# A change to a kernel

A Trainium2 kernel in raw Bass. Each change is traced through the code before it is run; then its result is given, and at the end why.

## The inputs

From the reference program:

~~~python
D_MODEL = 2048
BATCH = 1
SEQ = 256
DEPTH = 1
DEC_BATCH = 8
DEC_SEQ = 1
PAST_LEN = 2048
PAGE_SIZE = 128
N_META = 16
N_HEADS = 8
DK = D_MODEL // 16
DV = D_MODEL // N_HEADS
D_CONV = D_MODEL
CONV_W = 3
D_FF = 11 * D_MODEL // 4
CHUNK = 128
EPS = 1e-6
D_IN_PROJ = 4 * D_CONV + 2 * N_HEADS * DK + 3 * N_HEADS * DV + 2 * N_HEADS
kernel_name = 'hybrid_shortconv_mlstm_decoder_step'
_drawn_inputs = setup_inputs
def setup_inputs(seed: int = 0) -> dict:
    key = jax.random.key(seed)
    ks = jax.random.split(key, 20)
    def nrm(k, shape, scale):
        return jax.random.normal(k, shape, jnp.float32) * scale
    return {
        'x_prompt': nrm(ks[0], (BATCH, SEQ, D_MODEL), 1.0),
        'x_sample': nrm(ks[1], (DEC_BATCH, DEC_SEQ, D_MODEL), 1.0),
        'state_mlstm_C': nrm(ks[2], (DEPTH, DEC_BATCH, N_HEADS, DK, DV), DK ** -0.5),
        'state_mlstm_n': nrm(ks[3], (DEPTH, DEC_BATCH, N_HEADS, DK), DK ** -0.5),
        'state_mlstm_m': nrm(ks[4], (DEPTH, DEC_BATCH, N_HEADS), 1.0),
        'state_shortconv': nrm(ks[5], (DEPTH, DEC_BATCH, CONV_W - 1, D_CONV), 0.5),
        'state_ffnconv': nrm(ks[6], (DEPTH, DEC_BATCH, CONV_W - 1, 2 * D_FF), 0.5),
        'meta_tokens': nrm(ks[7], (N_META, D_MODEL), 1.0),
        'norm1_g': 1.0 + nrm(ks[8], (DEPTH, D_MODEL), 0.02),
        'w_in': nrm(ks[9], (DEPTH, D_MODEL, D_IN_PROJ), D_MODEL ** -0.5),
        'b_if': jnp.concatenate([nrm(ks[10], (DEPTH, N_HEADS), 0.1),
                                 3.0 + nrm(ks[11], (DEPTH, N_HEADS), 0.5)], axis=-1),
        'w_shortconv': nrm(ks[12], (DEPTH, CONV_W, D_CONV), CONV_W ** -0.5),
        'w_out': nrm(ks[13], (DEPTH, D_MODEL, D_MODEL), D_MODEL ** -0.5),
        'norm2_g': 1.0 + nrm(ks[14], (DEPTH, D_MODEL), 0.02),
        'w_up': nrm(ks[15], (DEPTH, D_MODEL, 2 * D_FF), D_MODEL ** -0.5),
        'w_ffconv': nrm(ks[16], (DEPTH, CONV_W, 2 * D_FF), CONV_W ** -0.5),
        'w_down': nrm(ks[17], (DEPTH, D_FF, D_MODEL), D_FF ** -0.5),
        'norm_f_g': 1.0 + nrm(ks[18], (D_MODEL,), 0.02),
    }
def setup_inputs(seed=0):
    import zlib
    import numpy as np
    out = dict(_drawn_inputs(seed))
    spreads = {}
    factors = {'norm2_g': 2.904, 'norm_f_g': 2.826}
    for name, (base, spread) in spreads.items():
        noise = np.random.default_rng([zlib.crc32(name.encode()), seed]).standard_normal(out[name].shape)
        drawn = base * np.exp(spread * noise) if base else spread * noise
        out[name] = __import__('jax').numpy.asarray(drawn.astype(out[name].dtype))
    for name, factor in factors.items():
        out[name] = (out[name] * factor).astype(out[name].dtype)
    return out
~~~

## The kernel

This version passes the check below. Parts that the changes do not touch are left out, as marked.

~~~python
import numpy as np
import concourse.bass as bass
from concourse import mybir
from contextlib import ExitStack
def hybrid_decoder_step(nc, ins, outs, scratch_rows, scratch_v, scratch_q):
    f32, f32r = mybir.dt.float32, mybir.dt.float32r
    ALU, ACT = mybir.AluOpType, mybir.ActivationFunctionType
    (x_prompt, x_sample, state_C, state_n, state_m, state_sconv, state_fconv, meta, norm1_g,
     w_in, b_if, w_sconv, w_out, norm2_g, w_up, w_fconv, w_down, norm_f_g) = ins
    (y_prompt, y_sample, p_C, p_n, p_m, p_sconv, p_fconv,
     s_C, s_n, s_m, s_sconv, s_fconv) = outs
    P = 128
    D = w_in.shape[1]
    NMETA = meta.shape[0]
    SEQ = x_prompt.shape[1]
    NS = x_sample.shape[0]
    H = state_C.shape[2]
    DK, DV = state_C.shape[3], state_C.shape[4]
    DFF = w_down.shape[1]
    EPS = 1e-6
    KSCALE = DK ** -0.5
    KT = D // P
    FT = DFF // P
    TP = NMETA + SEQ
    NT = TP + NS
    CW = w_sconv.shape[1]
    C0 = NMETA - 2 * (CW - 1)
    M0 = NMETA - (CW - 1)
    NCU = NT - C0
    NM = NT - M0
    PM = TP - M0
    NF = NT - NMETA
    T2 = TP - 2 * P
    TL = NT - 2 * P
    NLAST = CW - 1 + NS
    OU, OC, OB = 0, D, 2 * D
    OQ = 3 * D
    OK = OQ + H * DK
    OV = OK + H * DK
    OO = OV + H * DV
    OIF = OO + H * DV
    OGA = OIF + 2 * H
    OGB = OGA + D
# ... lines 44 to 49 stand in the diff
    HSS = 4
    CH = 2
    FC = FT // CH
    DOWN_UNITS = ((0, 8), (8, 8), (16, FC - 16))
    HEAD_U = 32
    U_B = H * HEAD_U
    U_C = U_B + 2 * KT
    U_CH = 4 * FC + 3 * KT
    S_B = U_B // 2
    S_C = S_B + KT
    S_CH = 2 * FC + KT
# ... lines 61 to 67 left out
    GF = 32
    GR = GF + H
    ctx = ExitStack()
    with ctx:
        def sb(name, shape, dt=f32):
            return ctx.enter_context(nc.sbuf_tensor(name, shape, dt))
        def sem(name):
            return ctx.enter_context(nc.semaphore(name))
        xres = sb("xres", [P, KT, NT])
        xh = sb("xh", [P, KT, NT], f32r)
        xl = sb("xl", [P, KT, NT], f32r)
        w_raw = sb("w_raw", [P, RING, KU * P])
        w_hi = sb("w_hi", [P, RING, KU * P], f32r)
        w_lo = sb("w_lo", [P, RING, KU * P], f32r)
        ident = sb("ident", [P, P])
        ones = sb("ones", [P, P])
# ... lines 84 to 86 left out
        pre_f = sb("pre_f", [P, 2 * FT, NS])
# ... lines 88 to 90 left out
        up_last = sb("up_last", [P, NLAST, 2 * FT])
        acc = sb("acc", [P, NM])
        scn = sb("scn", [P, 2 * P + NS * H])
# ... lines 94 to 99 stand in the diff
        cursor = [0]
        def at(name, shape, dt=f32):
            size = int(np.prod(shape[1:])) * 4
            size = (size + 31) // 32 * 32
            t = nc.alloc_sbuf_tensor_at(name, shape, dt, offset=base + cursor[0])
            cursor[0] += size
            assert cursor[0] <= REGION, (name, cursor[0])
            return t
# ... lines 108 to 152 left out
        x_tok = at("x_tok", [P, 3, D])
        var_rows = at("var_rows", [6 * KT, P])
        wf_rows = at("wf_rows", [2 * FT, CW, P])
        sc_rows = at("sc_rows", [P, 2, P])
        n_rows = at("n_rows", [NS * H, P])
# ... lines 158 to 172 stand in the diff
        cursor[0] = 2 * KT * NM * 4 + 2 * NS * DV * 4 + 22 * 1024
        sq_junk = at("sq_junk", [P, D])
        cursor[0] = 2 * KT * NM * 4 + 2 * NS * DV * 4 + 30 * 1024
        diag = at("diag", [P, 3, P])
# ... lines 177 to 179 left out
        ig = gz[0:H, :]
        bcum = at("bcum", [H, TP])
        a_row = at("a_row", [H, TP])
        a_max = at("a_max", [H, TP])
        m_row = at("m_row", [H, TP])
        pre_exp = at("pre_exp", [H, PM + 3 * NS])
# ... lines 186 to 192 stand in the diff
        sqs = at("sqs", [P, NM])
# ... lines 194 to 202 left out
        gg = at("gg", [P, NF])
# ... lines 204 to 212 stand in the diff
        cursor[0] = hh_b
# ... lines 214 to 219 left out
        bank = [ctx.enter_context(nc.psum_tensor(f"strip{i}", [P, 512], f32)) for i in range(RING)]
        aux = [ctx.enter_context(nc.psum_tensor(f"aux{i}", [P, 512], f32)) for i in range(4)]
        unit_landed = [sem(f"unit_landed{i}") for i in range(RING)]
        hi_done = sem("hi_done")
        lo_done = sem("lo_done")
# ... lines 225 to 231 stand in the diff
        x_turned, x_copied, x_kept, xh_done, xl_done = (
            sem("x_turned"), sem("x_copied"), sem("x_kept"), sem("xh_done"), sem("xl_done"))
        gw_split, gz_done, scale_done, msq_clear, bias_in = (
            sem("gw_split"), sem("gz_done"), sem("scale_done"), sem("msq_clear"), sem("bias_in"))
        ssq_done, ms_done, rms_done, rtok_done, diag_done = (
            sem("ssq_done"), sem("ms_done"), sem("rms_done"), sem("rtok_done"), sem("diag_done"))
# ... lines 238 to 244 stand in the diff
        arg_done, exp_done, masked, g3_done, p_done = (
            sem("arg_done"), sem("exp_done"), sem("masked"), sem("g3_done"), sem("p_done"))
# ... lines 247 to 258 left out
        sq_done, acc_done, x2g_step, acc_clear = (
            sem("sq_done"), sem("acc_done"), sem("x2g_step"), sem("acc_clear"))
        last_turned, last_copied, r2_spread, r2_step, r2_root = (
            sem("last_turned"), sem("last_copied"), sem("r2_spread"), sem("r2_step"), sem("r2_root"))
# ... lines 263 to 268 left out
        last_stored, moved, stored = sem("last_stored"), sem("moved"), sem("stored")
        x_bank = (bank[2], bank[3], aux[2], aux[3])
# ... lines 271 to 273 left out
        def out_of(s):
            return s + 1 + RING
        def col(c, j):
# ... lines 277 to 291 stand in the diff
                             src).then_inc(unit_landed[slot], 16)
            w_in_v = w_in[0].rearrange("(k p) n -> p k n", p=P)
# ... lines 294 to 296 left out
            def load_strip(u, i, view, c):
                for h in range(2):
                    load(u + h, (i + h) % RING, view[:, h * KU:(h + 1) * KU, bass.ds(c, P)], KU)
            def front(n):
# ... lines 301 to 311 stand in the diff
                        load_strip(n * HEAD_U + 8 + 12 * jj + 2 * s, 2 * s, w_in_v, n * DV + o + jj * P)
# ... lines 313 to 340 left out
        def _(g):
            g.memset(ident[:, :], 0.0).then_inc(const_done, 1)
            g.memset(ones[:, :], 1.0).then_inc(const_done, 1)
            g.wait_ge(const_done, 2)
            g.affine_select(out=ident[:, :], in_=ident[:, :], compare_op=ALU.not_equal, fill=1.0,
# ... lines 346 to 359 stand in the diff
                o = c * GF
                g.tensor_scalar(gwh[:, :, o:o + H], gw[:, :, c * H:(c + 1) * H], 1.0, None, ALU.mult)\
                 .then_inc(gw_split, 1)
            g.wait_ge(gw_split, 4)
            for c in (0, 1):
# ... lines 365 to 376 stand in the diff
            g.dma_start(s_fconv[0, :, 0, :], state_fconv[0, :, 1, :]).then_inc(moved, 16)
            g.wait_ge(gz_done, 1)
# ... lines 379 to 387 left out
            for c0, q0, s0, nr, nq in ((0, M0, 0, P, PM), (W1, P, P, P, PM - Q1), (W2, 2 * P, 2 * P, T2, T2)):
                g.affine_select(out=mask[0:nr, c0:c0 + nq], in_=mask[0:nr, c0:c0 + nq], compare_op=ALU.is_ge,
# ... lines 390 to 396 stand in the diff
            g.tensor_tensor(pre_s[:, :, :], scv[:, 0], spread(3 * KT, KT), ALU.mult).then_inc(pre_step, 1)
# ... lines 398 to 413 stand in the diff
                g.tensor_tensor(wsc[:, :], rb[:, R_W:R_W + NS], scale_t[:, :], ALU.mult).then_inc(wsc_done, 1)
                g.tensor_tensor(qkd[:, :, 2], dec, ones[:, 0:NS], ALU.mult).then_inc(qkd_done, 1)
# ... lines 416 to 418 left out
                g.tensor_tensor(qkd[:, :, 1], k_t[:, TP:NT], wsc[:, :], ALU.mult).then_inc(qkd_done, 1)
# ... lines 420 to 425 stand in the diff
                    g.wait_ge(evacuated, out_of(s + 1))
# ... lines 427 to 455 left out
                    g.tensor_tensor(so[:, :], so[:, :], h_t[:, jj, :], ALU.mult).then_inc(b_done, 1)
# ... lines 457 to 463 stand in the diff
            with g.Fori(0, KT) as m:
# ... lines 465 to 482 left out
        def _(act):
            def split_hi(u, slot, n16):
                act.wait_ge(unit_landed[slot], n16)
                act.wait_ge(unit_used, u + 1)
                act.activation(w_hi[:, slot, :], w_raw[:, slot, :], ACT.Copy).then_inc(hi_done, 1)
            def step(n, per, base_u, i):
# ... lines 489 to 502 stand in the diff
            for k in range(KT):
                act.wait_ge(x_turned, k + 1)
                act.activation(xh[:, k, :], x_bank[k % 4][:, 0:NT], ACT.Copy, scale=vecs[:, k:k + 1])\
# ... lines 506 to 536 stand in the diff
                for i in range(8):
                    step(n, HEAD_U, 0, i)
                    if first and i == 4:
                        act.wait_ge(g_step, 3)
# ... lines 541 to 549 stand in the diff
                            act.activation(fct[:, :, :, :].rearrange("p b t f -> p (b t f)")[:, 512 * t:512 * t + 512],
                                           aux[2 + t][:, :], ACT.Copy).then_inc(copied, 1)
# ... lines 552 to 554 left out
                    if first and i == 6:
                        act.wait_ge(s_step, 12)
# ... lines 557 to 566 stand in the diff
                        act.dma_start(c_st[:, :, :].rearrange("p j v -> p (j v)"), state_C_v[n]).then_inc(c_in, 16)
                    if first and i == 7:
# ... lines 569 to 574 left out
            def back(n, first=False, last=False):
                j0 = n * 2
# ... lines 577 to 585 stand in the diff
# ... lines 586 to 644 left out
            with act.Fori(0, KT // 4) as n:
                for q in range(4):
                    step(n, 8, U_B, 2 * q)
                    step(n, 8, U_B, 2 * q + 1)
# ... lines 649 to 654 stand in the diff
             .then_inc(last_copied, 1)
            act.activation(no[:, :], aux[3][0:NS * H, 2 * P:3 * P], ACT.Copy)
# ... lines 657 to 660 left out
            act.dma_start(p_sconv[0, 0].rearrange("t (j p) -> j t p", p=P), co[:, 0:CW - 1, :])\
             .then_inc(last_stored, 16)
            act.dma_start(s_sconv[0, :, CW - 2, :].rearrange("b (j p) -> j b p", p=P), co[:, CW - 1:, :])\
# ... lines 664 to 669 stand in the diff
# ... lines 670 to 681 left out
            for m in range(KT):
                for i in range(3):
# ... lines 684 to 690 stand in the diff
                        act.activation(uo[:, 4 * t:4 * t + w, :].rearrange("f t p -> f (t p)"),
                                       aux[t][0:2 * FT, 0:w * P], ACT.Copy).then_inc(up_copied, 1)
# ... lines 693 to 711 left out
            for h in range(4):
                c = slice(h * D // 4, (h + 1) * D // 4)
                src = yt[:, 1, c] if h < 3 else aux[1][:, :]
# ... lines 715 to 717 left out
# ... lines 718 to 724 stand in the diff
            def split_lo(u, slot):
                v.wait_ge(hi_done, u + 1)
                v.tensor_tensor(w_lo[:, slot, :], w_raw[:, slot, :], w_hi[:, slot, :].bitcast(f32),
                                ALU.subtract).then_inc(lo_done, 1)
# ... lines 729 to 748 left out
            for k in range(KT):
# ... lines 750 to 755 left out
# ... lines 756 to 764 stand in the diff
            v.tensor_scalar(msq[0:TL, 2:3], ssq[0:TL, 2:3], 1.0 / D, EPS, ALU.mult, ALU.add).then_inc(ms_done, 1)
# ... lines 766 to 772 left out
            def front(n, first=False):
                u0 = n * HEAD_U
                s0 = n * 16
                for i in range(8):
                    step(n, HEAD_U, 0, i)
                    if first and i == 3:
                        v.wait_ge(r_spread, 1)
                        v.tensor_copy(rbc[:, :], aux[3][:, 0:NT]).then_inc(r_done, 1)
# ... lines 781 to 787 stand in the diff
                        v.scalar_tensor_tensor(out=gabs[GF:GR, :], in0=gz[GF:GR, :], scalar=-1.0, in1=gz[GF:GR, :],
                                               op0=ALU.mult, op1=ALU.min).then_inc(g_step, 1)
                        take(u0 + 1, 0, q_t[:, :], M0, NM)
                    if first and i == 4:
# ... lines 792 to 799 left out
                        v.wait_ge(s_step, 2)
                        v.tensor_tensor(a_row[:, :], ig[:, 0:TP], bcum[:, :], ALU.subtract).then_inc(s_step, 1)
# ... lines 802 to 821 stand in the diff
                        take(u0 + 3, 1, k_t[:, :], 0, NT)
# ... lines 823 to 1058 left out
        def _(pe):
            def turn(out, in_, k):
                return pe.transpose(out, in_, ident[0:k, 0:k])
            pe.sem_inc(unit_used, RING)
# ... lines 1063 to 1116 stand in the diff
                    for at_k, sm, value in waits:
# ... lines 1118 to 1124 left out
                for k in range(kk):
                    w = slice(k * P, (k + 1) * P)
# ... lines 1127 to 1134 stand in the diff
                    unit(u + h, (i + h) % RING, b, h * KU, KU, rh, rl, c0, c1, h == 0, h == 1, waits)
# ... lines 1136 to 1158 stand in the diff
                        pe.wait_ge(copied, 3)
                        for t in range(8):
                            mm = turn(aux[2 + t // 4][:, (t % 4) * P:(t % 4 + 1) * P], fc_rows[:, t, :], P)
# ... lines 1162 to 1173 left out
            def back(n):
                for s in range(4, 16):
                    wide = (s - 4) % 6 < 2
                    mix_strip(n, s, C0 if wide else M0, NT)
                    if s == 4:
                        pe.wait_ge(evacuated, out_of(n * 16 + 3))
                        for c0, k0, nr, q0, nq in ((0, 0, P, 0, PM), (W1, P, P, Q1, PM - Q1), (W2, 2 * P, T2, Q2, T2)):
                            mm = pe.matmul(aux[0][0:nr, c0:c0 + nq], k_t[:, k0:k0 + nr], q_t[:, q0:q0 + nq],
                                           start=True, stop=True)
                        mm.then_inc(scores_done, 1)
                        for t in range(2):
                            for w in range(2):
                                turn(aux[1][:, t * DV + w * P:t * DV + (w + 1) * P], v_t[:, w, t * P:(t + 1) * P], P)
                            turn(aux[2][:, t * P:(t + 1) * P], k_t[:, t * P:(t + 1) * P], P)
                        for w in range(2):
                            turn(aux[2][0:T2 + NS, (2 + w) * P:(3 + w) * P], v_t[:, w, 2 * P:NT], P)
                        turn(aux[3][0:T2, 0:P], k_t[:, 2 * P:TP], P).then_inc(kv_turned, 1)
                    if s == 5:
                        pe.wait_ge(kv_done, n + 1)
                        pe.wait_ge(qkd_done, n * 3 + 3)
                        turn(aux[3][0:3 * NS, QC:QC + P], qkd[:, :, :].rearrange("p b t -> p (b t)"), P)\
                            .then_inc(qkd_turned, 1)
                    if s == 6:
                        pe.wait_ge(p_done, n + 1)
                        pe.wait_ge(vs_done, n * 2 + 2)
                        for a in range(3):
                            for t, (c0, q0) in enumerate(((0, 0), (W1, Q1), (W2, Q2))):
                                lhs = ones[:, :] if a == 2 else v_tok[:, t, a * P:(a + 1) * P]
                                mm = pe.matmul(aux[a][:, q0:PM], lhs, pt[:, c0:c0 + PM - q0], start=(t == 0), stop=(t == 2))
                        mm.then_inc(num_done, 1)
                        for t in range(3):
                            mm = pe.matmul(aux[3][:, 0:DV + 1], kg[:, t, :], v_tok[:, t, :], start=(t == 0), stop=(t == 2))
                        mm.then_inc(cn_done, 1)
                    if s == 10:
                        pe.wait_ge(qn_done, n + 1)
                        pe.matmul(aux[0][:, PM + 2 * NS:PM + 3 * NS], ones[:, :], qp[:, :], start=True, stop=True)
                        pe.wait_ge(sel_done, 1)
                        pe.wait_ge(sacc_step, (n + 1) * (JG + 1))
                        for w in range(2):
                            mm = pe.matmul(aux[0][:, PM + w * NS:PM + (w + 1) * NS], sacc[:, 0, w * P:(w + 1) * P],
                                           sel[:, :], start=True, stop=True)
                        mm.then_inc(sample_done, 1)
# ... lines 1216 to 1230 left out
            pe.wait_ge(n_step, 2 * H)
# ... lines 1232 to 1240 stand in the diff
                    waits = [(x - k, sm, value) for x, sm, value in need if k <= x < k + kk]
                    if h == 2 and bank_free is not None:
                        waits.append((2,) + bank_free)
# ... lines 1244 to 1252 stand in the diff
                    for q in range(4):
                        up_strip(c, i, q)
# ... lines 1255 to 1315 left out
~~~

## The check

Each version is built for the chip and then run in the instruction-level simulator with its race detector on. The run must end, and the outputs must be finite and agree with the reference within bounds. A version can fail by a data race, a semaphore race, a deadlock, NaN or inf, wrong values, a read of memory that it has not written, or a refusal by the build. The simulator fills memory that was never written with NaN and refuses most reads of bytes that still belong to an earlier tile. The race detector takes semaphore waits and drains, with what follows from them, as order. Queue order serves between TensorE's matmuls and transposes, except in the row-tile case below; on another engine it does not order a compute instruction's write after an earlier compute instruction's read, whatever the distance. It also counts as data races, when nothing orders them, two engines on one PSUM bank and 32-partition quadrant, reads included; two matmuls from different row tiles of one tiling mode into one bank and quadrant; and two Pool instructions in which different Q7 cores both read or both write the same 16 partitions, the cores being counted from each operand's start partition. A wait on an engine's compute instruction covers its earlier compute instructions. Most reads of SBUF or PSUM bytes last written under another tensor's name are refused, padding included.

## Change 1, to the kernel above

~~~diff
--- before.py
+++ after.py
@@ -44,6 +44,7 @@
     GS = P // NS
     JG = DK // GS
     QC = DV + 8
+    PB = 6 * KT + CW * 2 * FT + 8
     KU = 8
     RING = 4
     HST = 5
@@ -94,6 +95,8 @@
         a3 = sb("a3", [P, 3, H])
         scale_t = sb("scale_t", [P, NS])
         sel = sb("sel", [P, NS])
+        m_last = sb("m_last", [H, NS + 1])
+        mo = sb("mo", [NS + 1, H])
         base = (nc.sbuf_base + 31) // 32 * 32
         REGION = (nc.sbuf_usable_end - base - 64) // 32 * 32
         sb("region", [P, REGION // 4])
@@ -158,15 +161,17 @@
         gwh = at("gwh", [P, KT, GR], f32r)
         gwl = at("gwl", [P, KT, GR], f32r)
         b_col = at("b_col", [GR, 1])
+        b_row = at("b_row", [1, GR])
+        m_rows = at("m_rows", [NS, H])
         ssq = at("ssq", [P, 3])
         rms = at("rms", [P, 3])
         msq = at("msq", [P, 3])
         rtok = at("rtok", [P, 3])
         assert cursor[0] <= 2 * KT * NM * 4
         cursor[0] = 2 * KT * NM * 4
+        tmp_f = at("tmp_f", [P, 2 * FT, NS])
+        fct = at("fct", [P, NS, CW - 1, 2 * FT])
         fc_rows = at("fc_rows", [P, 11, P])
-        fct = at("fct", [P, NS, CW - 1, 2 * FT])
-        tmp_f = at("tmp_f", [P, 2 * FT, NS])
         gw = at("gw", [P, KT, 2 * H])
         gex = at("gex", [GR, NT])
         assert cursor[0] <= 2 * KT * NM * 4 + 2 * NS * DV * 4
@@ -186,7 +191,6 @@
         rows = at("rows", [H, RW])
         mp = at("mp", [H, NS])
         lf_m = at("lf_m", [H, NS])
-        m_samp = at("m_samp", [H, NS])
         ones_row = at("ones_row", [H, TP])
         cursor[0] = 2 * KT * NM * 4
         x2s = at("x2s", [P, NM])
@@ -204,9 +208,8 @@
         hid = at("hid", [P, NF])
         x3 = at("x3", [P, 2, NF])
         xg3 = at("xg3", [P, 2, NF])
-        rf = at("rf", [P, 3])
-        rfm = at("rfm", [P, 3])
-        rfr = at("rfr", [P, 3])
+        rfs = at("rfs", [P, 9])
+        rf, rfm, rfr = rfs[:, 0:3], rfs[:, 3:6], rfs[:, 6:9]
         hh_b = cursor[0]
         cursor[0] = 0
         hl = at("hl", [P, FC, NF], f32r)
@@ -225,7 +228,9 @@
         unit_used = sem("unit_used")
         evacuated = sem("evacuated")
         norm_in, params_in, states_in, gates_in = sem("norm_in"), sem("params_in"), sem("states_in"), sem("gates_in")
-        x_in = [sem("x_in0"), sem("x_in1")]
+        x_in = [sem(f"x_in{q}") for q in range(4)]
+        ends_in = sem("ends_in")
+        first_lo, mp_done, bias_done = sem("first_lo"), sem("mp_done"), sem("bias_done")
         fconv_in = sem("fconv_in")
         const_done = sem("const_done")
         norm_turned, params_turned, copied = sem("norm_turned"), sem("params_turned"), sem("copied")
@@ -238,7 +243,7 @@
         r_spread, r_done = sem("r_spread"), sem("r_done")
         f_turned, g_step, g_act = sem("f_turned"), sem("g_step"), sem("g_act")
         s_step, a_turned, a3_done = sem("s_step"), sem("a_turned"), sem("a3_done")
-        rows_done, rows_stored, m_stored, rb_in = sem("rows_done"), sem("rows_stored"), sem("m_stored"), sem("rb_in")
+        rows_done, rows_stored, rb_in = sem("rows_done"), sem("rows_stored"), sem("rb_in")
         pre_step = sem("pre_step")
         c_in, c_stored, vs_stored, vb_in, pc_stored = (
             sem("c_in"), sem("c_stored"), sem("vs_stored"), sem("vb_in"), sem("pc_stored"))
@@ -277,15 +282,14 @@
             return vecs[:, bass.ds(c * KT + j, 1)]
         @block.sync
         def _(sp):
-            x_t = [(0, 0, NMETA, meta), (0, NMETA, P, x_prompt[0, 0:P - NMETA, :]),
+            x_t = [(0, NMETA, P, x_prompt[0, 0:P - NMETA, :]),
                    (1, 0, P, x_prompt[0, P - NMETA:2 * P - NMETA, :]),
-                   (2, 0, T2, x_prompt[0, 2 * P - NMETA:SEQ, :]),
-                   (2, T2, TL, x_sample[:, 0, :])]
+                   (2, 0, T2, x_prompt[0, 2 * P - NMETA:SEQ, :])]
             sp.sem_inc(lo_done, RING)
-            def load_x(h):
+            def load_x(q):
                 for j, a, b, src in x_t:
-                    c = slice(h * D // 2, (h + 1) * D // 2)
-                    sp.dma_start(x_tok[a:b, j, c], src[:, c]).then_inc(x_in[h], 16)
+                    c = slice(q * D // 4, (q + 1) * D // 4)
+                    sp.dma_start(x_tok[a:b, j, c], src[:, c]).then_inc(x_in[q], 16)
             def load(u, slot, src, kk):
                 sp.wait_ge(lo_done, u + 1)
                 sp.dma_start(w_raw[:, slot, 0:kk * P].rearrange("p (k n) -> p k n", k=kk),
@@ -301,11 +305,18 @@
                 for s, c in enumerate((OQ + n * DK, OK + n * DK, OV + n * DV, OV + n * DV + P)):
                     load_strip(n * HEAD_U + 2 * s, 2 * s, w_in_v, c)
             def first_front():
-                for h in range(2):
-                    load_x(h)
-                    load(h, h, w_in_v[:, h * KU:(h + 1) * KU, OQ:OQ + P], KU)
-                for s, c in enumerate((OK, OV, OV + P)):
-                    load_strip(2 * (s + 1), 2 * (s + 1), w_in_v, c)
+                def first_unit(s, h, c):
+                    load(2 * s + h, 2 * s + h, w_in_v[:, h * KU:(h + 1) * KU, c:c + P], KU)
+                load_x(0)
+                first_unit(0, 0, OQ)
+                load_x(1)
+                first_unit(1, 0, OK)
+                load_x(2)
+                load_x(3)
+                first_unit(0, 1, OQ)
+                first_unit(1, 1, OK)
+                for s, c in enumerate((OV, OV + P)):
+                    load_strip(2 * (s + 2), 2 * (s + 2), w_in_v, c)
             def back(n):
                 for jj in range(2):
                     for s, o in enumerate((OU, OC, OB, OGA, OO, OGB)):
@@ -346,14 +357,22 @@
                             base=0, pattern=[[-1, P]], channel_multiplier=1).then_inc(const_done, 1)
             g.memset(acc[:, :], 0.0).then_inc(const_done, 1)
             g.memset(msq[:, :], 1.0).then_inc(msq_clear, 1)
-            g.memset(b_col[:, :], 0.0).then_inc(const_done, 1)
+            g.memset(b_row[:, :], 0.0).then_inc(const_done, 1)
             g.memset(a3[:, :, :], 0.0).then_inc(const_done, 1)
             g.memset(ones_row[:, :], 1.0).then_inc(const_done, 1)
             g.memset(gwh[:, :, :].bitcast(f32), 0.0).then_inc(gw_split, 1)
             g.memset(gwl[:, :, :].bitcast(f32), 0.0).then_inc(gw_split, 1)
-            for u in range(2):
-                g.wait_ge(hi_done, u + 1)
-                g.tensor_tensor(w_lo[:, u, :], w_raw[:, u, :], w_hi[:, u, :].bitcast(f32), ALU.subtract).then_inc(lo_done, 1)
+            g.wait_ge(const_done, 6)
+            g.dma_start(sc_rows[:, :, :], state_sconv[0].rearrange("b t (j p) -> (b t j) p", p=P)
+                        .rearrange("(h r) p -> r h p", h=2)).then_inc(states_in, 16)
+            g.dma_start(n_rows[:, :], state_n[0].rearrange("b h k -> (b h) k")).then_inc(states_in, 16)
+            g.dma_start(m_rows[:, :], state_m[0]).then_inc(states_in, 16)
+            for c in range(2):
+                g.dma_start(b_row[:, c * GF:c * GF + H], b_if[:, c * H:(c + 1) * H]).then_inc(bias_in, 16)
+            for i, u in enumerate((0, 2)):
+                g.wait_ge(hi_done, i + 1)
+                g.tensor_tensor(w_lo[:, u, :], w_raw[:, u, :], w_hi[:, u, :].bitcast(f32), ALU.subtract)\
+                 .then_inc(first_lo, 1)
             g.wait_ge(gates_in, 16)
             g.wait_ge(gw_split, 2)
             for c in (0, 1):
@@ -365,12 +384,7 @@
                 o = c * GF
                 g.tensor_tensor(gwl[:, :, o:o + H], gw[:, :, c * H:(c + 1) * H], gwh[:, :, o:o + H].bitcast(f32),
                                 ALU.subtract).then_inc(gw_split, 1)
-            g.wait_ge(x_in[1], 16 * 5)
-            g.dma_start(sc_rows[:, :, :], state_sconv[0].rearrange("b t (j p) -> (b t j) p", p=P)
-                        .rearrange("(h r) p -> r h p", h=2)).then_inc(states_in, 16)
-            g.dma_start(n_rows[:, :], state_n[0].rearrange("b h k -> (b h) k")).then_inc(states_in, 16)
-            with nc.allow_non_contiguous_dma(reason="64 stabilisers"):
-                g.dma_start(mp[:, :], state_m[0].rearrange("b h -> h b")).then_inc(states_in, 16)
+            g.wait_ge(x_in[3], 16 * 3)
             g.dma_start(fc_rows[:, :, :], state_fconv[0].rearrange("b t (f p) -> (b t f) p", p=P)
                         .rearrange("(h r) p -> r h p", r=P)).then_inc(fconv_in, 16)
             g.dma_start(s_sconv[0, :, 0, :], state_sconv[0, :, 1, :]).then_inc(moved, 16)
@@ -390,7 +404,7 @@
                                 fill=0.0, base=q0 - s0, pattern=[[1, nq]], channel_multiplier=-1)\
                  .then_inc(const_done, 1)
             scv = scn[:, 0:2 * P].rearrange("p (b t j) -> p t j b", b=NS, t=CW - 1)
-            g.wait_ge(copied, 6)
+            g.wait_ge(copied, 3)
             def spread(lo, n):
                 return vecs[:, lo:lo + n].unsqueeze(2).broadcast_to([P, n, NS])
             ts = tmp_f[:, 0:KT, :]
@@ -398,16 +412,17 @@
             g.tensor_tensor(ts, scv[:, 1], spread(4 * KT, KT), ALU.mult).then_inc(pre_step, 1)
             g.wait_ge(pre_step, 2)
             g.tensor_tensor(pre_s[:, :, :], pre_s[:, :, :], ts, ALU.add).then_inc(pre_step, 1)
-            fcv = fct[:, :, :, :].rearrange("p b t f -> p t f b")
-            g.tensor_tensor(pre_f[:, :, :], fcv[:, 0], spread(6 * KT, 2 * FT), ALU.mult).then_inc(pre_step, 1)
-            g.wait_ge(pre_step, 3)
-            g.tensor_tensor(tmp_f[:, :, :], fcv[:, 1], spread(6 * KT + 2 * FT, 2 * FT), ALU.mult)\
-             .then_inc(pre_step, 1)
-            g.wait_ge(pre_step, 5)
-            g.tensor_tensor(pre_f[:, :, :], pre_f[:, :, :], tmp_f[:, :, :], ALU.add).then_inc(pre_step, 1)
-            g.wait_ge(pre_step, 6)
+            def conv_state():
+                g.wait_ge(copied, 6)
+                fcv = fct[:, :, :, :].rearrange("p b t f -> p t f b")
+                g.tensor_tensor(pre_f[:, :, :], fcv[:, 0], spread(6 * KT, 2 * FT), ALU.mult).then_inc(pre_step, 1)
+                g.wait_ge(pre_step, 3)
+                g.tensor_tensor(tmp_f[:, :, :], fcv[:, 1], spread(6 * KT + 2 * FT, 2 * FT), ALU.mult)\
+                 .then_inc(pre_step, 1)
+                g.wait_ge(pre_step, 5)
+                g.tensor_tensor(pre_f[:, :, :], pre_f[:, :, :], tmp_f[:, :, :], ALU.add).then_inc(pre_step, 1)
             dec = rb[:, R_DEC:R_DEC + NS]
-            def back(n):
+            def back(n, first=False):
                 s0 = n * 16
                 j0 = n * 2
                 g.wait_ge(rb_in, n * 16 + 16)
@@ -420,6 +435,8 @@
                 g.wait_ge(exp_done, n + 1)
                 g.tensor_tensor(g3[:, :], wx[:, WG:WN], scale_t[:, 0:3], ALU.mult).then_inc(g3_done, 1)
                 g.tensor_tensor(wx[:, 0:WG], wx[:, 0:WG], mask[:, 0:WG], ALU.mult).then_inc(masked, 1)
+                if first:
+                    conv_state()
                 for jj in range(2):
                     j = j0 + jj
                     s = s0 + 4 + 6 * jj
@@ -457,7 +474,7 @@
                     g.wait_ge(ag_done, j + 1)
                     g.wait_ge(b_done, j + 1)
                     g.tensor_tensor(mx[:, :], a_gated[:, :], so[:, :], ALU.add).then_inc(mixed, 1)
-            back(0)
+            back(0, first=True)
             with g.Fori(1, H) as n:
                 back(n)
             g.sem_inc(acc_done, 1)
@@ -489,14 +506,16 @@
                 u4 = n * per + (base_u + i + RING)
                 split_hi(u4, i % RING, n * (16 * per // RING) + 16 * ((base_u + i) // RING + 2))
             act.dma_start(var_rows[0:KT, :], norm1_g[0].rearrange("(j p) -> j p", p=P)).then_inc(norm_in, 16)
-            act.dma_start(gw[:, :, :], w_in[0].rearrange("(k p) n -> p k n", p=P)[:, :, OIF:OIF + 2 * H])\
-             .then_inc(gates_in, 16)
+            act.dma_start(x_tok[0:NMETA, 0, :], meta).then_inc(ends_in, 16)
+            act.dma_start(x_tok[T2:TL, 2, :], x_sample[:, 0, :]).then_inc(ends_in, 16)
             for c, src in ((1, norm2_g[0]), (2, norm_f_g)):
                 act.dma_start(var_rows[c * KT:(c + 1) * KT, :], src.rearrange("(j p) -> j p", p=P))\
                  .then_inc(params_in, 16)
             act.dma_start(var_rows[3 * KT:6 * KT, :], w_sconv[0].rearrange("c (j p) -> (c j) p", p=P))\
              .then_inc(params_in, 16)
             act.dma_start(wf_rows[:, :, :], w_fconv[0].rearrange("c (f p) -> f c p", p=P)).then_inc(params_in, 16)
+            act.dma_start(gw[:, :, :], w_in[0].rearrange("(k p) n -> p k n", p=P)[:, :, OIF:OIF + 2 * H])\
+             .then_inc(gates_in, 16)
             act.wait_ge(norm_turned, 1)
             act.activation(vecs[:, 0:KT], aux[0][:, 0:KT], ACT.Copy).then_inc(copied, 1)
             act.wait_ge(copied, 1)
@@ -506,31 +525,33 @@
                  .then_inc(xh_done, 1)
                 if k % 2 == 1:
                     act.activation(xres[:, k, :], x_bank[k % 4][:, 0:NT], ACT.Copy).then_inc(x_copied, 1)
+                if k == 3:
+                    split_hi(0, 0, 16)
                 if k == 7:
-                    split_hi(0, 0, 16)
-                if k == 11:
-                    split_hi(1, 1, 16)
+                    split_hi(2, 2, 16)
             def squares(j):
                 r = P if j < 2 else TL
                 if j > 0:
                     act.wait_ge(ssq_done, j)
                 act.activation(sq_junk[0:r, :], x_tok[0:r, j, :], ACT.Square, accum_out=ssq[0:r, j:j + 1])\
                  .then_inc(ssq_done, 1)
-            for u in range(2, RING):
+            for u in (1, 3):
                 split_hi(u, u, 16)
             act.wait_ge(const_done, 5)
-            for c in range(2):
-                act.dma_start(b_col[c * GF:c * GF + H, :], b_if[0, c * H:(c + 1) * H].rearrange("(h a) -> h a", a=1))\
-                   .then_inc(bias_in, 16)
             act.activation(scale_t[:, :], ones[:, 0:NS], ACT.Copy, scale=KSCALE).then_inc(scale_done, 1)
-            act.wait_ge(x_in[0], 16 * 5)
-            act.wait_ge(x_in[1], 16 * 5)
+            act.wait_ge(ends_in, 16 * 2)
+            for q in range(4):
+                act.wait_ge(x_in[q], 16 * 3)
             for j in range(3):
                 squares(j)
             act.wait_ge(ms_done, 2)
             act.activation(rms[:, :], msq[:, :], ACT.Sqrt).then_inc(rms_done, 1)
             act.wait_ge(params_turned, 1)
             act.activation(vecs[:, KT:], aux[0][:, KT:6 * KT + CW * 2 * FT], ACT.Copy).then_inc(copied, 1)
+            act.activation(b_col[:, :], aux[0][0:GR, PB:PB + 1], ACT.Copy).then_inc(bias_done, 1)
+            act.activation(mp[:, :], aux[0][0:H, PB + 8:PB + 8 + NS], ACT.Copy).then_inc(mp_done, 1)
+            act.wait_ge(f_turned, 1)
+            act.activation(scn[:, :], aux[2][:, 0:2 * P + NS * H], ACT.Copy).then_inc(copied, 1)
             state_C_v = state_C[0].rearrange("b h (g j) v -> h g b (j v)", j=JG)
             s_C_v = s_C[0].rearrange("b h (g j) v -> h g b (j v)", j=JG)
             def front(n, first=False):
@@ -541,9 +562,6 @@
                         act.activation(gex[GF:GR, :], gabs[GF:GR, :], ACT.Exp).then_inc(g_act, 1)
                         act.wait_ge(g_step, 4)
                         act.activation(gabs[GF:GR, :], gex[GF:GR, :], ACT.Ln).then_inc(g_act, 1)
-                    if first and i == 3:
-                        act.wait_ge(f_turned, 1)
-                        act.activation(scn[:, :], aux[2][:, 0:2 * P + NS * H], ACT.Copy).then_inc(copied, 1)
                     if first and i == 6:
                         for t in range(2):
                             act.wait_ge(f_turned, 2 + t)
@@ -557,10 +575,6 @@
                         act.activation(rows[:, R_EM:RW], pre_exp[:, :], ACT.Exp).then_inc(rows_done, 1)
                         act.wait_ge(rows_done, 1)
                         act.dma_start(scratch_rows, rows[:, :]).then_inc(rows_stored, 16)
-                        act.dma_start(p_m.rearrange("a b h -> h (a b)"), m_row[:, TP - 1:TP])\
-                         .then_inc(m_stored, 16)
-                        with nc.allow_non_contiguous_dma(reason="64 stabilisers"):
-                            act.dma_start(s_m[0].rearrange("b h -> h b"), m_samp[:, :]).then_inc(m_stored, 16)
                     if not first and i == 2:
                         act.wait_ge(c_updated, n * (JG // 2))
                         act.wait_ge(c_stored, n * 16)
@@ -577,9 +591,8 @@
                 s0 = n * 16
                 for i in range(8, HEAD_U):
                     step(n, HEAD_U, 0, i)
-                    if first and i == 8:
+                    if first and i == 11:
                         act.wait_ge(pre_step, 6)
-                        act.wait_ge(m_stored, 32)
                         act.dma_start(c_st[:, :, :].rearrange("p j v -> p (j v)"), state_C_v[n]).then_inc(c_in, 16)
                     if i == 9:
                         act.wait_ge(arg_done, n + 1)
@@ -649,6 +662,7 @@
                     act.wait_ge(evacuated, out_of(n * 4 + (S_B + q)))
                     square_into(n * 4 + q, x2s[:, :])
             act.wait_ge(last_turned, 1)
+            act.activation(mo[:, :], aux[0][0:NS + 1, 3 * P:3 * P + H], ACT.Copy)
             for t in range(2):
                 act.activation(co[:, 4 * t:4 * t + 4, :].rearrange("j t p -> j (t p)"), aux[1 + t][0:KT, :], ACT.Copy)
             act.activation(co[:, 8:10, :].rearrange("j t p -> j (t p)"), aux[3][0:KT, 0:2 * P], ACT.Copy)\
@@ -664,6 +678,8 @@
              .then_inc(last_stored, 16)
             act.dma_start(s_n[0].rearrange("b h k -> (b h) k"), no[:, :]).then_inc(last_stored, 16)
             act.dma_start(p_n[0, 0], pno[:, :]).then_inc(last_stored, 16)
+            act.dma_start(s_m[0], mo[0:NS, :]).then_inc(last_stored, 16)
+            act.dma_start(p_m[0], mo[NS:NS + 1, :]).then_inc(last_stored, 16)
             for c in range(CH):
                 u0 = U_C + c * U_CH
                 with act.Fori(0, FC // 2) as n:
@@ -684,7 +700,7 @@
                     if u1 + 3 * m + i + RING < U_END:
                         step(0, 12, u1, 3 * m + i)
                 if m == 0:
-                    act.wait_ge(last_stored, 16 * 4)
+                    act.wait_ge(last_stored, 16 * 6)
                     for t in range(3):
                         act.wait_ge(up_turned, t + 1)
                         w = min(4, NLAST - 4 * t)
@@ -718,7 +734,6 @@
             act.wait_ge(pc_stored, 16 * H)
             act.wait_ge(c_stored, 16 * H)
             act.wait_ge(moved, 16 * 2)
-            act.wait_ge(m_stored, 16 * 2)
             act.wait_ge(stored, 16 * (2 + 4 + 4 + 1))
         @block.vector
         def _(v):
@@ -756,9 +771,11 @@
                 v.scalar_tensor_tensor(out=xl[:, k, :], in0=xres[:, k, :], scalar=vecs[:, k:k + 1],
                                        in1=xh[:, k, :].bitcast(f32), op0=ALU.mult, op1=ALU.subtract)\
                                         .then_inc(xl_done, 1)
-            v.wait_ge(lo_done, RING + 2)
-            for u in range(2, RING):
-                split_lo(u, u)
+            for i, u in enumerate((1, 3)):
+                v.wait_ge(first_lo, i + 1)
+                v.wait_ge(hi_done, i + 3)
+                v.tensor_tensor(w_lo[:, u, :], w_raw[:, u, :], w_hi[:, u, :].bitcast(f32), ALU.subtract)\
+                 .then_inc(lo_done, 2)
             v.wait_ge(ssq_done, 3)
             v.wait_ge(msq_clear, 1)
             v.tensor_scalar(msq[:, 0:2], ssq[:, 0:2], 1.0 / D, EPS, ALU.mult, ALU.add).then_inc(ms_done, 1)
@@ -781,7 +798,7 @@
                         v.wait_ge(r_done, 1)
                         v.wait_ge(gz_done, 1)
                         v.tensor_tensor(gz[:, :], aux[1][0:GR, 0:NT], rbc[0:GR, :], ALU.mult).then_inc(g_step, 1)
-                        v.wait_ge(bias_in, 32)
+                        v.wait_ge(bias_done, 1)
                         v.wait_ge(g_step, 1)
                         v.tensor_scalar(gz[:, :], gz[:, :], b_col[:, :], None, ALU.add).then_inc(g_step, 1)
                         v.wait_ge(g_step, 2)
@@ -802,20 +819,21 @@
                         v.wait_ge(s_step, 3)
                         v.tensor_tensor_scan(a_max[:, :], ones_row[:, :], a_row[:, :], 0.0, ALU.mult, ALU.max)\
                          .then_inc(s_step, 1)
-                        v.wait_ge(states_in, 48)
+                        v.wait_ge(mp_done, 1)
                         v.tensor_tensor(lf_m[:, :], lf[:, TP:NT], mp[:, :], ALU.add).then_inc(s_step, 1)
                         v.wait_ge(s_step, 5)
                         v.tensor_scalar(rows[:, 0:PM], a_max[:, M0:TP], -1.0, None, ALU.mult).then_inc(s_step, 1)
                         v.tensor_tensor(m_row[:, :], bcum[:, :], a_max[:, :], ALU.add).then_inc(s_step, 1)
-                        v.tensor_tensor(m_samp[:, :], lf_m[:, :], ig[:, TP:NT], ALU.max).then_inc(s_step, 1)
+                        v.tensor_tensor(m_last[:, 0:NS], lf_m[:, :], ig[:, TP:NT], ALU.max).then_inc(s_step, 1)
                         v.wait_ge(s_step, 8)
                         v.tensor_scalar(pre_exp[:, 0:PM], m_row[:, M0:TP], -1.0, None, ALU.mult).then_inc(s_step, 1)
-                        v.tensor_tensor(pre_exp[:, PM:PM + NS], lf_m[:, :], m_samp[:, :], ALU.subtract)\
+                        v.tensor_tensor(pre_exp[:, PM:PM + NS], lf_m[:, :], m_last[:, 0:NS], ALU.subtract)\
                          .then_inc(s_step, 1)
-                        v.tensor_tensor(pre_exp[:, PM + NS:PM + 2 * NS], ig[:, TP:NT], m_samp[:, :], ALU.subtract)\
+                        v.tensor_tensor(pre_exp[:, PM + NS:PM + 2 * NS], ig[:, TP:NT], m_last[:, 0:NS], ALU.subtract)\
                          .then_inc(s_step, 1)
-                        v.tensor_scalar(pre_exp[:, PM + 2 * NS:PM + 3 * NS], m_samp[:, :], -1.0, None, ALU.mult)\
+                        v.tensor_scalar(pre_exp[:, PM + 2 * NS:PM + 3 * NS], m_last[:, 0:NS], -1.0, None, ALU.mult)\
                          .then_inc(s_step, 1)
+                        v.tensor_scalar(m_last[:, NS:NS + 1], m_row[:, TP - 1:TP], 1.0, None, ALU.mult).then_inc(s_step, 1)
                     if i == 1 and not first:
                         take(u0 + 1, 0, q_t[:, :], M0, NM)
                     if i == 3:
@@ -1063,54 +1081,72 @@
             pe.wait_ge(const_done, 3)
             pe.wait_ge(norm_in, 16)
             turn(aux[0][:, 0:KT], var_rows[0:KT, :], KT).then_inc(norm_turned, 1)
-            def turn_x(k):
-                if k % (KT // 2) == 0:
-                    pe.wait_ge(x_in[k // (KT // 2)], 16 * 5)
-                if k >= 4:
-                    pe.wait_ge(xl_done, k - 3)
-                for j in range(3):
-                    r = P if j < 2 else TL
-                    mm = turn(x_bank[k % 4][:, j * P:j * P + r], x_tok[0:r, j, k * P:(k + 1) * P], r)
-                mm.then_inc(x_turned, 1)
-            def first_hi(k):
-                if k % KU == 0:
-                    pe.wait_ge(hi_done, k // KU + 1)
-                pe.wait_ge(xl_done, k + 1)
-                w = slice(k % KU * P, (k % KU + 1) * P)
-                for t, xt in enumerate((xh, xl)):
-                    pe.matmul(bank[0][:, 0:NM], w_hi[:, k // KU, w], xt[:, k, M0:NT], start=(k == 0 and t == 0), stop=False)
-            def first_lo(h):
-                pe.wait_ge(lo_done, h + 1 + RING)
+            def turn_x(lo, hi):
+                for k in range(lo, hi):
+                    if k % 4 == 0:
+                        pe.wait_ge(x_in[k // 4], 16 * 3)
+                    if k >= 4:
+                        pe.wait_ge(xl_done, k - 3)
+                    for j in range(3):
+                        r = P if j < 2 else TL
+                        mm = turn(x_bank[k % 4][:, j * P:j * P + r], x_tok[0:r, j, k * P:(k + 1) * P], r)
+                    mm.then_inc(x_turned, 1)
+            def first_hi(s, lo, hi):
+                c0 = M0 if s == 0 else 0
+                for k in range(lo, hi):
+                    if k % KU == 0:
+                        pe.wait_ge(hi_done, 1 + s + 2 * (k // KU))
+                    pe.wait_ge(xl_done, k + 1)
+                    w = slice(k % KU * P, (k % KU + 1) * P)
+                    for t, xt in enumerate((xh, xl)):
+                        pe.matmul(bank[s][:, 0:NT - c0], w_hi[:, 2 * s + k // KU, w], xt[:, k, c0:NT],
+                                  start=(k == 0 and t == 0), stop=False)
+            def first_lo_part(s, h):
+                c0 = M0 if s == 0 else 0
+                if h == 0:
+                    pe.wait_ge(first_lo, s + 1)
+                else:
+                    pe.wait_ge(lo_done, RING + 2 * (s + 1))
                 for k in range(KU):
-                    mm = pe.matmul(bank[0][:, 0:NM], w_lo[:, h, k * P:(k + 1) * P], xh[:, h * KU + k, M0:NT], start=False,
-                                   stop=(h == 1 and k == KU - 1))
-                mm.then_inc(unit_used, 1)
-            for k in range(KU):
-                turn_x(k)
-            for k in range(KU, KT):
-                turn_x(k)
-                if k < KU + 4:
-                    first_hi(2 * (k - KU))
-                    first_hi(2 * (k - KU) + 1)
-                if k == KU + 4:
-                    first_lo(0)
-                if k > KU + 4:
-                    first_hi(k - 5)
-            for k in range(KT - 5, KT):
-                first_hi(k)
-            first_lo(1)
+                    mm = pe.matmul(bank[s][:, 0:NT - c0], w_lo[:, 2 * s + h, k * P:(k + 1) * P], xh[:, h * KU + k, c0:NT],
+                                   start=False, stop=(h == 1 and k == KU - 1))
+                return mm
+            def gates(lo, hi):
+                for k in range(lo, hi):
+                    for t, (wt, xt) in enumerate(((gwh, xh), (gwh, xl), (gwl, xh))):
+                        mm = pe.matmul(aux[1][0:GR, 0:NT], wt[:, k, :], xt[:, k, :], start=(k == 0 and t == 0),
+                                       stop=(k == KT - 1 and t == 2))
+                return mm
+            pe.wait_ge(ends_in, 16 * 2)
+            turn_x(0, 4)
+            first_hi(0, 0, 2)
+            turn_x(4, 6)
+            first_hi(0, 2, 4)
+            turn_x(6, 8)
+            first_hi(0, 4, 8)
+            first_lo_part(0, 0).then_inc(unit_used, 1)
+            first_hi(1, 0, 8)
+            turn_x(8, 12)
+            first_lo_part(1, 0)
+            turn_x(12, 16)
+            first_hi(0, 8, 16)
+            first_lo_part(0, 1).then_inc(unit_used, 2)
+            pe.wait_ge(gw_split, 6)
+            gates(0, KT).then_inc(gz_done, 1)
+            first_hi(1, 8, 16)
+            first_lo_part(1, 1).then_inc(unit_used, 1)
             pe.wait_ge(params_in, 16 * 4)
             turn(aux[0][:, 0:6 * KT], var_rows[:, :], 6 * KT)
             for t in range(CW):
                 c = 6 * KT + t * 2 * FT
-                mm = turn(aux[0][:, c:c + 2 * FT], wf_rows[:, t, :], 2 * FT)
-            mm.then_inc(params_turned, 1)
-            pe.wait_ge(gw_split, 6)
-            for k in range(KT):
-                for t, (wt, xt) in enumerate(((gwh, xh), (gwh, xl), (gwl, xh))):
-                    mm = pe.matmul(aux[1][0:GR, 0:NT], wt[:, k, :], xt[:, k, :], start=(k == 0 and t == 0),
-                                   stop=(k == KT - 1 and t == 2))
-            mm.then_inc(gz_done, 1)
+                turn(aux[0][:, c:c + 2 * FT], wf_rows[:, t, :], 2 * FT)
+            pe.wait_ge(bias_in, 16 * 2)
+            pe.wait_ge(states_in, 48)
+            turn(aux[0][0:GR, PB:PB + 1], b_row[:, :], 1)
+            turn(aux[0][0:H, PB + 8:PB + 8 + NS], m_rows[:, :], NS).then_inc(params_turned, 1)
+            for t in range(2):
+                turn(aux[2][:, t * P:(t + 1) * P], sc_rows[:, t, :], P)
+            turn(aux[2][:, 2 * P:2 * P + NS * H], n_rows[:, :], NS * H).then_inc(f_turned, 1)
             def unit(u, slot, b, k0, kk, rh, rl, c0, c1, first, last, waits=()):
                 pe.wait_ge(hi_done, u + 1)
                 for k in range(kk):
@@ -1127,8 +1163,10 @@
                     mm = pe.matmul(bank[b][:, 0:c1 - c0], w_lo[:, slot, w], rh[:, k0 + k, c0:c1],
                                    start=False, stop=(last and k == kk - 1))
                 mm.then_inc(unit_used, 1)
-            def strip(s, u, i, b, rh, rl, c0, c1, need=()):
+            def strip(s, u, i, b, rh, rl, c0, c1, need=(), between=None):
                 for h in range(2):
+                    if h == 1 and between is not None:
+                        between()
                     waits = [(k - h * KU, sm, x) for k, sm, x in need if k // KU == h]
                     if h == 1:
                         waits.append((2, evacuated, s + 2))
@@ -1136,23 +1174,19 @@
             def tiles_ready(done, per, start, n):
                 return [(0, done, start + per * (n // 2)), (n // 2, done, start + per * (n - 2)),
                         (n - 2, done, start + per * (n - 1)), (n - 1, done, start + per * n)]
-            def mix_strip(n, s, c0, c1, need=()):
-                strip(n * 16 + s, n * HEAD_U + 2 * s, 2 * s, s % RING, xh, xl, c0, c1, need)
+            def mix_strip(n, s, c0, c1, between=None):
+                strip(n * 16 + s, n * HEAD_U + 2 * s, 2 * s, s % RING, xh, xl, c0, c1, (), between)
+            def spread_r():
+                pe.wait_ge(diag_done, 3)
+                for j in range(3):
+                    r = P if j < 2 else TL
+                    mm = pe.matmul(aux[3][:, j * P:j * P + r], ones[0:r, :], diag[0:r, j, 0:r], start=True, stop=True)
+                mm.then_inc(r_spread, 1)
             def front(n, first=False):
                 for s in range(4):
-                    if first and s == 0:
+                    if first and s < 2:
                         continue
-                    mix_strip(n, s, M0 if s == 0 else 0, NT)
-                    if first and s == 1:
-                        pe.wait_ge(diag_done, 3)
-                        for j in range(3):
-                            r = P if j < 2 else TL
-                            mm = pe.matmul(aux[3][:, j * P:j * P + r], ones[0:r, :], diag[0:r, j, 0:r], start=True, stop=True)
-                        mm.then_inc(r_spread, 1)
-                        pe.wait_ge(states_in, 48)
-                        for t in range(2):
-                            turn(aux[2][:, t * P:(t + 1) * P], sc_rows[:, t, :], P)
-                        turn(aux[2][:, 2 * P:2 * P + NS * H], n_rows[:, :], NS * H).then_inc(f_turned, 1)
+                    mix_strip(n, s, M0 if s == 0 else 0, NT, spread_r if first and s == 2 else None)
                     if first and s == 2:
                         pe.wait_ge(fconv_in, 16)
                         pe.wait_ge(r_done, 1)
@@ -1232,9 +1266,10 @@
             for t in range(NLAST):
                 turn(aux[1 + t // 4][0:KT, (t % 4) * P:(t % 4 + 1) * P], cu_last[:, t, :], P)
             turn(aux[3][0:NS * H, 2 * P:3 * P], n_new[:, :, :].rearrange("p b h -> p (b h)"), P)
+            turn(aux[0][0:NS + 1, 3 * P:3 * P + H], m_last[:, :], H)
             turn(aux[3][0:H, 3 * P:4 * P], pn_new[:, :], P).then_inc(last_turned, 1)
-            def up_strip(c, i, q, need=()):
-                strip(i * 4 + (S_C + c * S_CH + q), i * 8 + (U_C + c * U_CH + 2 * q), 2 * q, q, xh, xl, 0, NM, need)
+            def up_strip(c, i, q, need=(), between=None):
+                strip(i * 4 + (S_C + c * S_CH + q), i * 8 + (U_C + c * U_CH + 2 * q), 2 * q, q, xh, xl, 0, NM, need, between)
             def down_strip(c, i, q, need=(), bank_free=None):
                 u = i * 12 + (U_C + c * U_CH + 4 * FC + 3 * q)
                 for h, (k, kk) in enumerate(DOWN_UNITS):
@@ -1244,9 +1279,11 @@
                     unit(u + h, (3 * q + h) % RING, q, k, kk, hh, hl, 0, NF, h == 0, h == len(DOWN_UNITS) - 1, waits)
             for c in range(CH):
                 if c == 0:
-                    pe.wait_ge(acc_done, KT + 1)
-                    pe.matmul(aux[0][:, 0:NM], ones[:, :], acc[:, :], start=True, stop=True).then_inc(r2_spread, 1)
-                    up_strip(0, 0, 0, tiles_ready(x2g_step, 2, 1, KT))
+                    def spread_r2():
+                        pe.wait_ge(last_copied, 1)
+                        pe.wait_ge(acc_done, KT + 1)
+                        pe.matmul(aux[0][:, 0:NM], ones[:, :], acc[:, :], start=True, stop=True).then_inc(r2_spread, 1)
+                    up_strip(0, 0, 0, tiles_ready(x2g_step, 2, 1, KT), spread_r2)
                     for q in range(1, 4):
                         up_strip(0, 0, q)
                 with pe.Fori(1 if c == 0 else 0, FC // 2) as i:
~~~

### Trace

1. The hunks in order.
- Constants: `PB` added.
- SBUF: `m_last` [8,9] and `mo` [9,8] are new outside the region.
- Overlay: `b_row` and `m_rows` added; `tmp_f`, `fct`, `fc_rows` reordered; `m_samp` removed; `rf`, `rfm`, `rfr` become views of `rfs`.
- Semaphores: `x_in` becomes four; `ends_in`, `first_lo`, `mp_done`, `bias_done` added; `m_stored` removed.
- Sync: x is loaded in quarters, and first units in order 0, 2, 1, 3.
- Pool: state and bias DMAs come earlier, units 0 and 2 are split under `first_lo`, and `conv_state` moves into `back(0)`.
- Act: new DMA order, split order 0, 2, 1, 3, copies to `b_col` and `mp`, an earlier `scn` copy, the `c_st` load at i == 11, and `mo` with its stores.
- Vector: units 1 and 3 add 2 each to `lo_done`; `m_samp` becomes `m_last`.
- TensorE: new start-up, `spread_r` and `spread_r2` between strip halves, and a turn of `m_last` into aux[0].

2. Sizes: KT=16, 2*FT=88, NT=280, M0=14, NM=266, T2=16, TL=24, GR=40, so PB = 96+264+8 = 368. In aux[0], parameters fill 0:360, the bias column is 368, and mp takes 376:384, all below 512. The first region holds x_tok 24576, var_rows 512, wf_rows 1536, sc_rows 1024, n_rows 512, gwh and gwl 5120, b_col 32, b_row 160, m_rows 32, and four small ones 128. That is 33632 against 34048, so the assert holds. The second group is 2816+5632+5632+1024+1120 = 16224 against 16384, and holds. Outside the region growth is about 100 bytes; the full total cannot be formed.

3. x loading. Three DMAs per quarter use `x_in[q]`, and readers wait 48. A quarter is 512 columns, or four k tiles, matching `pe.wait_ge(x_in[k // 4], 16 * 3)`. Rows 0:16 of block 0 and 16:24 of block 2 come through `ends_in`, waited at 32 by PE and by Act before the squares. Every row read has a writer and a full-count wait.

4. Do the split counts still name the right unit? Act gives `hi_done` 1, 2, 3, 4 for units 0, 2, 1, 3. PE waits `1 + s + 2 * (k // KU)`: unit 0 at 1, unit 2 at 2, unit 1 at 3, unit 3 at 4. Pool waits 1 and 2 for units 0 and 2; Vector waits `hi_done` i+3, that is 3 and 4, for units 1 and 3. These agree.

5. Can sync overwrite w_raw early? `lo_done` starts at 4. Loads 4 and 5 wait 5 and 6, met when Vector's unit 1 makes 6; Vector had waited `first_lo` 1, so unit 0 is finished too. Loads 6 and 7 need 7 and 8, met at 8 after `first_lo` 2. Load 8 waits 9, met by the ordinary split of unit 4. Closed by `.then_inc(lo_done, 2)`.

6. `unit_used` starts at 4. `first_lo_part(0, 0)` makes 5, freeing slot 0. `first_lo_part(0, 1)` makes 7: unit 1 is done and unit 2's lo part was issued earlier, and the Trainium skill says matmuls complete in program order. `(1, 1)` makes 8. Act's units 4, 5, 6, 7 need 5, 6, 7, 8. A completion count of 6 for strip 0 can be met only by 7, and strip 1 only by 8.

7. Does start-up block? PE turns k=0..3, then needs `hi_done` 1, which Act issues after k == 3. It turns through 7, and Act splits unit 2 after k == 7, before `first_hi(1, 0, 8)`. PE then turns 8..15 with waits `xl_done` k-3, all on already turned tiles. `hi_done` 3 follows Act's loop, which of TensorE's turns and matmuls needs only those turns. `first_lo_part(0, 1)` needs `lo_done` 6, with Vector past its xl loop. Pool's gate split depends on `gates_in` and its memsets, so `gw_split` 6 arrives. No cycle.

8. PSUM at start-up. Each of bank[0] and bank[1] holds one group, with start only at its first matmul; the gates use aux[1]. aux[2] held x tile 14: is its turn by `sc_rows` safe? `first_hi(1, 8, 16)` waits `xl_done` up to 16; xl reads xh and xres, which have both copied the bank. The order holds through Vector's waits on `xh_done` and `x_kept` ahead of those reads.

9. The bias turn has input [1,40], output [40,1] and a 1x1 identity, in fp32. `m_rows` [8,8] gives [H,NS]. Both precede `params_turned`, and `bias_in` 32 and `states_in` 48 are full counts. `b_row` is wholly cleared before its DMAs: `g.wait_ge(const_done, 6)` covers the fifth increment, its memset. Rows 8:32 of `b_col` are thus zeros. Small turns start at partition 0, so there are no different row tiles. The next aux writes wait `copied` 3, whose `scn` copy follows the `b_col` and `mp` copies.

10. `spread_r` runs after unit 4. Vector waits `r_spread` at i == 3, after making lo parts through unit 7; those need `unit_used` 8 and Act's splits, which follow its waits for `params_turned` and `f_turned`, both issued before strip 2. `diag` needs `rms`, issued by Act before it waits for `params_turned`. PE waits `r_done` only after strip 2. This closes.

11. `conv_state` waits `copied` 6: vecs twice, scn, two fct copies and one further count, whose line is left out but was also required before. Its `pre_step` counts go 4, 5, 6, with waits 3 and 5 protecting tmp_f and pre_f. Act now waits 6 at i == 11, after the exp site at i == 9, so Pool can pass `exp_done` and masking first. Waiting at the old i == 8 would have been circular; i == 11 is not. PE can use units through 11 without that load. The place where `c_in` is awaited is left out.

12. Does something in head 0 reuse tmp_f or fct before `pre_step` 6? fct ends at 8448 in the group, 256 bytes past the first 8192. The later overlay addresses stand in left-out lines, so no collision can be named; `c_st` itself waits 6. This remains the main uncertainty.

13. m outputs. `m_last[:, 0:NS]` is the old m_samp, written as increment 8, and its readers follow `s_step` 8. Column NS adds count 13, later than Act's wait of 12. Transposed, it gives [9,8], rows 0:8 for s_m[0] and row 8 for p_m[0], both matching. The turn follows many later Vector completions. The last reader of aux[0] before it cannot be fully followed, because lines 823 to 1058 and 1216 to 1230 are left out.

14. `mo` is copied before the instruction that increments `last_copied`, so that wait covers it. `spread_r2` waits it before rewriting aux[0]. Act needs only `last_turned`, issued before the up strip. Unit 0 of that strip has its lo part from the four-unit lookahead, and its x2g waits are 17 in the first half and 29, 31, 33 in the second. Six stores match `act.wait_ge(last_stored, 16 * 6)`.

15. `rf`, `rfm` and `rfr` are disjoint column views with the old shapes. Nothing printed makes them illegal.

16. No fault is established. The riskiest new access is the delayed use of tmp_f and fct beside `c_st`; `act.wait_ge(pre_step, 6)` orders the visible overwrite. The forecast is a pass, with residual risk of a race in unseen overlays or aux[0] readers.

Verdict before the run: it passes the check (chance of passing: 77 in 100).

### Result

The version passed the check. It also gave the right result on a Trainium2 chip.

## Why change 1 passed

A near version deadlocked:

~~~text
DeadlockException: Deadlock detected!
simulate(): machine quiescent with 13 timeline(s) still parked — deadlock:
  Core 0: PE waits for ACT, ACT waits for PE.
  The program has branches, so an instruction said to be still to come may never run.
  Core 0: PE is stuck at I-4336 (EventSemaphore, just before kernel.py:1102): hi_done (Sem104) is 2 and must be >= 3. ACT I-1296 (Activation, kernel.py:504) would add 1, but comes 7 instructions after I-1285, where ACT is stuck; 177 more instructions would add to it.
[cut]
~~~

From that version to this one:

~~~diff
--- before.py
+++ after.py
@@ -1129,9 +1129,6 @@
             turn_x(8, 12)
             first_lo_part(1, 0)
-            first_hi(0, 8, 10)
-            turn_x(12, 14)
-            first_hi(0, 10, 12)
-            turn_x(14, 16)
-            first_hi(0, 12, 16)
+            turn_x(12, 16)
+            first_hi(0, 8, 16)
             first_lo_part(0, 1).then_inc(unit_used, 2)
             pe.wait_ge(gw_split, 6)
~~~

The place most easily broken is the new start-up order on TensorE. `first_hi(0, 8, 16)` begins with `pe.wait_ge(hi_done, 1 + s + 2 * (k // KU))`, which is 3 at k = 8. Act gives count 1 after k == 3 and count 2 after k == 7. Count 3, the split of unit 1, stands after Act's whole loop `for k in range(KT)`, whose last trip waits `x_turned` 16. So all sixteen turns must be issued before that wait. `turn_x(12, 16)` ahead of `first_hi(0, 8, 16)` does this.

The near version put `first_hi(0, 8, 10)` before `turn_x(12, 14)`. PE then stopped with 12 tiles turned. The message says `hi_done` is 2 and must be >= 3, and that Act's activation which would add 1 comes after the instruction where Act is stuck. Act's blocked wait is likely that of k = 12, for `x_turned` 13; the message does not name that semaphore.

The other waits before `turn_x(12, 16)` close. `first_hi(1, 0, 8)` needs `hi_done` 2. `first_lo_part(1, 0)` needs `first_lo` 2, which Pool gives after `hi_done` 2. The turns need `xl_done` up to 12, for tiles already turned.

The rule, a wait whose next producer stands behind a wait on the waiter, comes from the code; the message confirms it.

The trace in hindsight. The forecast was right. Step 7 decided it: `hi_done` 3 follows Act's loop, and the turns of 8 to 15 come first. It did not close the wait of `first_lo_part(1, 0)`, which stands between those turns and needs only `first_lo` 2.

Step 9 is false in "The next aux writes wait `copied` 3". `spread_r` writes aux[3] inside strip 2 and waits only `diag_done` 3; the wait for `copied` 3 comes after strip 2. The earlier x tile 15 in aux[3] is covered by `xl_done` 16.

Steps 6, 11, 12 and 13 rested partly on left-out lines. The pass settles in the simulator the open doubts about tmp_f and fct overlays and the earlier readers of aux[0]; the separate chip run gave the right result.

To carry over. When one engine's start-up work is interleaved by hand, find where the other engine issues the producer of each count, and check that every wait ahead of that producer is fed by work issued before the first engine's own wait.
